# A change to a kernel

A Trainium2 kernel in raw Bass. Each change is traced through the code before it is run; then its result is given, and at the end why.

## The inputs

From the reference program:

~~~python
D_MODEL = 1024
BATCH = 1
SEQ = 512
DEPTH = 2
DEC_BATCH = 8
DEC_SEQ = 16
PAST_LEN = 1024
CHUNK = 64
N_META = 16
Q_BLOCK = 128
EPS = 1e-6
MLA_HEADS = 8
QK_NOPE = 64
QK_ROPE = 32
V_HEAD = 64
Q_LORA = 256
KV_LORA = 128
ROPE_THETA = 10000.0
HG_HEADS = 4
HG_DK = 128
HG_DV = 128
D_FF = 2816
CONV_W = 3
MLA_WIDTH = MLA_HEADS * V_HEAD
HG_KW = HG_HEADS * HG_DK
HG_WIDTH = HG_HEADS * HG_DV
MIX_WIDTH = MLA_WIDTH + HG_WIDTH
IN_WIDTH = Q_LORA + KV_LORA + QK_ROPE + 2 * HG_KW + 2 * HG_WIDTH
kernel_name = 'hymba_mla_hgrn2_convglu_stream_step'
_drawn_inputs = setup_inputs
def setup_inputs(seed: int = 0) -> dict:
    key = jax.random.key(seed)
    ks = jax.random.split(key, 26)
    f32 = jnp.float32
    def nrm(k, shape, scale=1.0):
        return jax.random.normal(k, shape, f32) * scale
    def gain(k, shape):
        return 1.0 + 0.05 * jax.random.normal(k, shape, f32)
    return {
        'x_prompt': nrm(ks[0], (BATCH, SEQ, D_MODEL)),
        'x_sample': nrm(ks[1], (DEC_BATCH, DEC_SEQ, D_MODEL)),
        'cache_kv_latent': nrm(ks[2], (DEPTH, DEC_BATCH, PAST_LEN, KV_LORA)),
        'cache_k_rope': nrm(ks[3], (DEPTH, DEC_BATCH, PAST_LEN, QK_ROPE)),
        'state_hgrn': nrm(ks[4], (DEPTH, DEC_BATCH, HG_HEADS, HG_DK, HG_DV), 0.5),
        'state_ffn_conv': nrm(ks[5], (DEPTH, DEC_BATCH, CONV_W - 1, D_FF)),
        'meta_tokens': nrm(ks[6], (N_META, D_MODEL)),
        'w_in': nrm(ks[7], (DEPTH, D_MODEL, IN_WIDTH), D_MODEL ** -0.5),
        'norm_mix_pre': gain(ks[8], (DEPTH, D_MODEL)),
        'norm_mix_post': gain(ks[9], (DEPTH, D_MODEL)),
        'q_norm': gain(ks[10], (DEPTH, Q_LORA)),
        'kv_norm': gain(ks[11], (DEPTH, KV_LORA)),
        'w_uq': nrm(ks[12], (DEPTH, Q_LORA, MLA_HEADS * (QK_NOPE + QK_ROPE)), Q_LORA ** -0.5),
        'w_uk': nrm(ks[13], (DEPTH, KV_LORA, MLA_HEADS, QK_NOPE), KV_LORA ** -0.5),
        'w_uv': nrm(ks[14], (DEPTH, KV_LORA, MLA_HEADS, V_HEAD), KV_LORA ** -0.5),
        'hg_lower_bounds': 1.0 + 0.1 * jax.random.normal(ks[15], (DEPTH, HG_KW), f32),
        'hg_out_norm': gain(ks[16], (DEPTH, HG_DV)),
        'w_out': nrm(ks[17], (DEPTH, MIX_WIDTH, D_MODEL), MIX_WIDTH ** -0.5),
        'norm_ffn_pre': gain(ks[18], (DEPTH, D_MODEL)),
        'norm_ffn_post': gain(ks[19], (DEPTH, D_MODEL)),
        'w_ffn_up': nrm(ks[20], (DEPTH, D_MODEL, 2 * D_FF), D_MODEL ** -0.5),
        'ffn_conv_w': nrm(ks[21], (DEPTH, CONV_W, D_FF), CONV_W ** -0.5),
        'ffn_conv_b': nrm(ks[22], (DEPTH, D_FF), 0.01),
        'w_ffn_down': nrm(ks[23], (DEPTH, D_FF, D_MODEL), D_FF ** -0.5),
        'final_norm': gain(ks[24], (D_MODEL,)),
    }
def setup_inputs(seed=0):
    import zlib
    import numpy as np
    out = dict(_drawn_inputs(seed))
    spreads = {}
    factors = {'q_norm': 4.356, 'ffn_conv_b': 6.862}
    for name, (base, spread) in spreads.items():
        noise = np.random.default_rng([zlib.crc32(name.encode()), seed]).standard_normal(out[name].shape)
        drawn = base * np.exp(spread * noise) if base else spread * noise
        out[name] = __import__('jax').numpy.asarray(drawn.astype(out[name].dtype))
    for name, factor in factors.items():
        out[name] = (out[name] * factor).astype(out[name].dtype)
    return out
~~~

## The kernel

This version passes the check below. Parts that the changes do not touch are left out, as marked.

~~~python
from contextlib import ExitStack
import numpy as np
import concourse.bass as bass
from concourse import mybir
F32 = mybir.dt.float32
F32R = mybir.dt.float32r
U8 = mybir.dt.uint8
BF16 = mybir.dt.bfloat16
ALU = mybir.AluOpType
ACT = mybir.ActivationFunctionType
AX_X = mybir.AxisListType.X
P = 128
D = 1024
KD = D // P
DEPTH = 2
# ... lines 16 to 20 left out
T = PT + SAMP
# ... lines 22 to 27 left out
HG = 4
FF = 2816
KF = FF // P
FH = KF // 2
# ... lines 32 to 37 left out
W_PIECE = 1024
W_HALF = W_PIECE // 2
# ... lines 40 to 46 left out
NPL = 3
GROUPS = [(0, 2), (2, 6), (6, 10), (10, 14), (14, 18), (18, KF)]
NQ = len(GROUPS)
NS = KF - NPL
G4 = 4
KH = KD // 2
PRODUCTS = 7
B11, B21, T2, T3, T1, T4, B22 = range(PRODUCTS)
LATE = {B11: 1, B21: 0, T2: 1, T3: 0, T1: 0, T4: 1, B22: 0}
PAIRS = (B11, T2, T4)
def group_of(c):
    return next(q for q, (c0, c1) in enumerate(GROUPS) if c0 <= c < c1)
U_PROD, U_PASS, P_CHUNK, P_PASS = {}, {}, {}, {}
_u = _p = P_UP + 2 * NPL
for _q, (_c0, _c1) in enumerate(GROUPS):
    for _c in range(max(_c0, NPL), _c1):
# ... lines 63 to 74 left out
TILES = T_UP + 2 * NPL
C_MIXPRE, C_MIXPOST, C_FFNPRE, C_FFNPOST = 0, 8, 16, 24
C_QN, C_KVN, C_HGN, C_LB0, C_LB1, C_FIN, C_CB, C_CW = 32, 34, 35, 36, 40, 44, 52, 74
NCOL = C_CW + 3 * KF
def build(nc, a):
# ... lines 80 to 83 left out
    with ctx:
        def S(name):
            if name not in sems:
                sems[name] = ctx.enter_context(nc.semaphore(name))
            return sems[name]
        X = sb(ctx, "X", [P, KD, T])
        Y = sb(ctx, "Y", [P, KD, T])
        Hh = sb(ctx, "Hh", [P, KD, T], F32R)
        Hl = sb(ctx, "Hl", [P, KD, T], F32R)
        wraw = sb(ctx, "wraw", [P, RAW, W_PIECE])
        whi = sb(ctx, "whi", [P, SPL, W_PIECE], F32R)
        wlo = sb(ctx, "wlo", [P, SPL, W_PIECE], F32R)
# ... lines 96 to 104 left out
        cols = sb(ctx, "cols", [P, DEPTH, NCOL])
        lbs = sb(ctx, "lbs", [P, DEPTH, 2, HG])
        small = sb(ctx, "small", [P, 4])
        zero, eps, ind = small[:, 0:1], small[:, 1:2], small[:, 2:4]
        mask_f = Y[:, 0:2, 0:P * len(LEVELS) // 2]
        reset_f = Y[:, 2, :]
        ind_f = Y[:, 3, 0:DB]
# ... lines 112 to 164 left out
        s_new = Y[:, 0, PT:T]
        m_new = Y[:, 1, PT:PT + DB]
# ... lines 167 to 184 left out
        cout = sb(ff, "cout", [P, KF, 2 + DB * 2])
        wff = sb(ff, "wff", [P, 2, W_PIECE])
        t23 = sb(ff, "t23", [P, 3, W_HALF])
        t2, t3 = t23[:, 0:2, :], t23[:, 2, :]
# ... lines 189 to 196 left out
        whi_x = sb(ex, "whi_x", [P, W_PIECE], F32R)
        wlo_x = sb(ex, "wlo_x", [P, W_PIECE], F32R)
        ex.close()
        ff.close()
        def chunk_no(l, c):
            return l * NS + c - NPL
        def unit_of(j, i):
            return j // NS * UNITS_L + U_PROD[j % NS + NPL] + i
        def product_of(u):
            return next(((c, u - u0) for c, u0 in U_PROD.items() if u0 <= u < u0 + PRODUCTS), None)
        def piece_of(u):
            q = next((q for q, u0 in U_PASS.items() if u0 <= u < u0 + GROUPS[q][1] - GROUPS[q][0]), None)
            return u if q is None else P_PASS[q] + u - U_PASS[q]
        def raw_slot(p):
            return p % 2 if p < P_UP + 2 * NPL else p % 4
        def raw_of(p):
            return wraw[:, p % 2, :] if raw_slot(p) < 2 else wff[:, p % 2, :]
        def last_unit(p):
            for c, p0 in P_CHUNK.items():
                if p0 <= p < p0 + 2:
                    return U_PROD[c] + (T4, B22)[p - p0]
            return next((U_PASS[q] + p - p0 for q, p0 in P_PASS.items() if p0 <= p < p0 + GROUPS[q][1] - GROUPS[q][0]), p)
        def parts_of(p):
            for c, p0 in P_CHUNK.items():
                if p0 <= p < p0 + 2:
                    return [(S_UP[c // FH] + 2 * (c % FH) + p - p0, 0, W_PIECE, 0)]
            for q, p0 in P_PASS.items():
                c0, c1 = GROUPS[q]
# ... lines 225 to 236 left out
            return [(stored(p), 0, W_PIECE, 0)]
# ... lines 238 to 241 left out
        for _g in range(DEPTH * PIECES):
# ... lines 243 to 249 left out
        for _g in range(DEPTH * UNITS_L):
            if _g % UNITS_L == UNITS_L - 1:
                ring[_g], users[_g] = None, [_g - UNITS_L + 1 + U_PROD[KF - 1] + T1]
# ... lines 253 to 261 left out
        def unit_in(w, x, g):
            if ring[g] is None:
                return x[:, :]
            c = W_HALF * (ring[g] % 2)
            return w[:, ring[g] // 2, c:c + (W_HALF if product_of(g % UNITS_L) else W_PIECE)]
# ... lines 267 to 274 left out
        def pair_in(w, g):
            return w[:, :, :].rearrange("p s c -> p (s c)")[:, W_HALF * ring[g]:W_HALF * ring[g] + W_PIECE]\
                .rearrange("p (a c) -> p a c", a=2)
        def raw_pair(g):
            c, i = product_of(g % UNITS_L)
            j = chunk_no(g // UNITS_L, c)
            if i == B11:
                return raw_of(P_CHUNK[c]).rearrange("p (a c) -> p a c", a=2)
            if i == T2:
                return t23[:, 0:3:2, :] if j % 2 == 0 else t23[:, 1:3, :]
            return (wraw if raw_slot(P_CHUNK[c]) < 2 else wff)[:, :, W_HALF:W_PIECE]
        def raw_unit(g):
# ... lines 287 to 290 left out
            j = chunk_no(g // UNITS_L, c)
            a, v = raw_of(P_CHUNK[c]), raw_of(P_CHUNK[c] + 1)
            return {B11: a[:, 0:W_HALF], B21: a[:, W_HALF:W_PIECE], T2: t2[:, j % 2, :], T3: t3[:, :],
                    T1: v[:, 0:W_HALF], T4: a[:, W_HALF:W_PIECE], B22: v[:, W_HALF:W_PIECE]}[i]
        def raw_ready(g):
            l, u = divmod(g, UNITS_L)
            if not product_of(u):
                return loaded[l * PIECES + piece_of(u)]
            c, i = product_of(u)
            if i in (B11, B21):
                return loaded[l * PIECES + P_CHUNK[c]]
            if i == B22:
# ... lines 303 to 310 stand in the diff
            return l * (KD + 3 * NS) + n + 1
        def dve_took(l, c):
            return l * (NS + (NQ - 2) * KD + 3) + c - NPL + 1 + (group_of(c) - 1) * KD
        def pb(name):
            return ctx.enter_context(nc.psum_tensor(name, [P, 1024], F32))
        G = [pb("G0"), pb("G1")]
        WA, WB = pb("WA"), pb("WB")
        def PS(tt):
            i = tt % TILES
            return WB if i in (2, T_OUT + KD - 3, T_UP + 2) else WA if i in (3, T_UK, T_UP + 3) else \
# ... lines 321 to 339 left out
        for n in range(DEPTH * N_NORM + 1):
# ... lines 341 to 363 left out
        def down_added(l, q, n):
            return l * (NS + (NQ - 2) * KD + 3) + GROUPS[q][1] - NPL + (q - 1) * KD + n + 1
        def s_split(l, i):
            return S_DVE * l + (13, 14, 19, 21)[i]
        S_DVE, S_ACT = 21, KH + 5
# ... lines 369 to 376 left out
        def product_no(l, c, i):
            return chunk_no(l, c) * PRODUCTS + i + 1
        def unit_end(g):
# ... lines 380 to 382 left out
            for q, u0 in U_PASS.items():
                n = GROUPS[q][1] - GROUPS[q][0]
# ... lines 385 to 390 left out
        _i = P_UP + 2 * NPL - 1
        for _u in range(U_PROD[NPL], UNITS_L):
# ... lines 393 to 421 left out
        def hq(h): return Y[:, 4 * (h % 2) + 0, :]
        def hk(h): return Y[:, 4 * (h % 2) + 1, :]
        def hG(h): return Y[:, 4 * (h % 2) + 2, :]
        def hv(h): return Y[:, 4 * (h % 2) + 3, :]
# ... lines 426 to 429 left out
        def xh_slot(i, k):
            return (sq[:, k % 2, :], wff[:, k % 2, 0:T])[i == 2 * DEPTH and k % 4 >= 2]
        def xh_uses_before(i, x, k):
            u, v = 2 * KD * i + KD * x + k, KD * x + k
            if i < 2 * DEPTH or v < 2:
# ... lines 435 to 440 left out
        def cols_of(x):
            return slice(HALF * x, HALF * x + HALF)
# ... lines 443 to 446 left out
        def _(sp):
            def x_in(x, k):
                sp.dma_start(X[:, k, cols_of(x)], a["xT"][k, :, cols_of(x)]).then_inc(S(x_in_at(x, k)[0]), 16)
# ... lines 450 to 455 left out
            def turned_rows(half):
                for i in range(4):
                    sp.dma_start(Y[64:96, 4 * half + i, :], q_turned[32 * i:32 * i + 32, :]).then_inc(S("q_rope"), 16)
# ... lines 459 to 462 left out
            def sum_parts(l, c):
                j, b22 = chunk_no(l, c), a["wstream"][l, S_UP[c // FH] + 2 * (c % FH) + 1][:, W_HALF:W_PIECE]
                if j >= 2:
                    sp.wait_ge(S("w_split"), unit_of(j - 2, T4) + 1)
                sp.dma_start(t2[:, j % 2, :], b22).then_inc(S(f"t2_in{j % 2}"), 16)
                if j:
                    sp.wait_ge(S("w_split"), unit_of(j - 1, T3) + 1)
                sp.dma_start(t3[:, :], b22).then_inc(S("t3_in"), 16)
            for g in range(DEPTH * PIECES):
# ... lines 472 to 483 left out
                if g % PIECES == P_OUT + 2:
# ... lines 485 to 488 left out
                    sp.dma_start(Y[96:100, 0:4, :], a["qrows"][:, 0:4, :]).then_inc(S("rows_first"), 16)
                if g % PIECES == P_OUT + 3:
# ... lines 491 to 495 left out
                    sp.dma_start(Y[96:100, 4:8, :], a["qrows"][:, 4:8, :]).then_inc(S("rows_rest"), 16)
# ... lines 497 to 501 left out
                if p == P_CHUNK[NPL]:
# ... lines 503 to 525 left out
            def y_out(x, k):
                sp.wait_ge(S("y_out" if x else "y_scaled"), k + 1)
                sp.dma_start(a["o_y"][k, :, cols_of(x)], Y[:, k, cols_of(x)]).then_inc(S("out"), 16)
# ... lines 529 to 535 left out
        def _(pool):
# ... lines 537 to 545 left out
            def add_turned(l, half):
# ... lines 547 to 551 left out
                pool.tensor_tensor(q_turned, tmp[:, 0, :], tmp[:, 1, :], ALU.add).then_inc(S("roped"), 1)
            def split_out(l, heads):
                pool.wait_ge(S("tile"), l * TILES + T_UQ)
                for h in heads:
                    n = l * HG + h
                    pool.wait_ge(S("ob"), n + 1)
                    pool.tensor_tensor(Hh[:, 4 + h, :], ob[:, h, :], zero[:, 0:1].broadcast_to([P, T]), ALU.add)\
                        .then_inc(S("ob_hi"), 1)
                    pool.wait_ge(S("ob_hi"), n + 1)
                    pool.tensor_tensor(Hl[:, 4 + h, :], ob[:, h, :], Hh[:, 4 + h, :], ALU.subtract).then_inc(S("ob_split"), 1)
            def normalize(l):
                for u in range(NU):
                    h, j = UNITS[u]
                    n = unit_keys(j)
                    pool.wait_ge(S("inv_sum"), l * NU + u + 1)
                    pp = Pp(h, j)
                    pool.tensor_tensor(pp, pp, mx[:, 4 * (h % 2) + j, 2:3].broadcast_to([P, n]), ALU.mult)\
                        .then_inc(S("probs"), 1)
            def sum_wait(l, c, i):
                pool.wait_ge(S(summed(l, c, i)[0]), summed(l, c, i)[1])
            def sum_t1(l, c):
# ... lines 573 to 587 stand in the diff
                pool.dma_start(t3[:, :], a["wstream"][l, S_UP[c // FH] + 2 * (c % FH) + 1][:, 0:W_HALF],
                               accum_op=ALU.add).then_inc(S("T3"), 16)
            def sum_t4(l, c):
# ... lines 591 to 597 stand in the diff
                        add_turned(l, 0)
                        add_turned(l, 1)
                    decay_state(l, h)
                pool.wait_ge(S("s0_decayed"), HG * (l + 1))
                pool.wait_ge(S("q_rope"), 128 * (l + 1))
                pool.wait_ge(S("kpe"), l + 1)
                for i in range(4):
                    x, r = i // 2, i % 2
                    if l or i:
                        pool.wait_ge(S("qpe"), 4 * l + i)
                    pool.tensor_copy((acc, R)[x][64 + 32 * r:96 + 32 * r, 0:512].rearrange("p (b h t) -> p h b t", h=HM, t=DT),
                                           Y[64:96, :, PT + 64 * x:PT + 64 * x + 64].rearrange("p h (b t) -> p h b t", t=DT))\
                        .then_inc(S("qpe"), 1)
                pool.wait_ge(S("qpe"), 4 * l + 4)
# ... lines 612 to 624 stand in the diff
                return pe.matmul(out, lhsT, rhs, start=start, stop=stop, skip_group_check=True)
            def tr(out, in_):
                n = in_.shape[0]
                return pe.transpose(out, in_, ident[0:n, 0:n])
            def norm_sum(n, ps):
                sem, c = adder[squares(n + 1) - 1]
                pe.wait_ge(S(sem), c)
                mm(bank(ps, 1), ones[:, :], acc[:, cols_of(1)]).then_inc(S("ssum"), 1)
            def norm_sum_a(done, ps):
                pe.wait_ge(S("acc_a"), done)
                mm(bank(ps, 0), ones[:, :], acc[:, cols_of(0)]).then_inc(S("ssum_a"), 1)
            def square_half(i, x, k):
                pe.wait_ge(S("sqh"), 2 * KD * i + KD * x + k + 1)
                mm(bank(WA, x), ones[:, :], xh_slot(i, k)[:, cols_of(x)], k == 0, k == KD - 1).then_inc(S("sqh_summed"), 1)
# ... lines 639 to 680 left out
            def half_tile(tt, chunks, rh, rl, x, part, done):
                for i in range(*part):
# ... lines 683 to 686 left out
                    mm(o, wl, rh[:, k, cols_of(x)], i == 0, False)
                    mm(o, wh, rh[:, k, cols_of(x)], False, False)
                    m = mm(o, wh, rl[:, k, cols_of(x)], False, last)
# ... lines 690 to 730 left out
            def chunk(l, c):
                j, s, q = chunk_no(l, c), c % 2, group_of(c)
                x_, y_, z_ = bank(G[s], 0), bank(G[s], 1), bank(WA, s)
                lo, hi = slice(0, KH), slice(KH, KD)
                a_, b_ = cols_of(0), cols_of(1)
# ... lines 736 to 745 left out
                if c - 2 >= max(GROUPS[q][0], NPL):
                    pe.wait_ge(S("gl"), 2 * (l * KF + c - 2) + 1)
# ... lines 748 to 755 left out
                if c == NPL:
                    pe.wait_ge(S("s_dve"), s_split(l, 0))
                pe.wait_ge(S("act_took"), act_took(l, c, 0))
                product(T2, x_, Sh[:, 1, :, :], Sl[:, 1, :, :], False)
                if c == NPL:
                    pe.wait_ge(S("s_dve"), s_split(l, 1))
                    tt = l * TILES + T_UP + 3
                    pe.wait_ge(S(f"evac{tt % 2}"), slot_use(tt))
                product(T3, z_, Sh[:, 2, :, :], Sl[:, 2, :, :], True)
                if c == NPL:
                    pe.wait_ge(S("s_dve"), s_split(l, 2))
                pe.wait_ge(S("act_took"), act_took(l, c, 1))
                product(T1, x_, Sh[:, 0, :, :], Sl[:, 0, :, :], False)
                pe.wait_ge(S("act_took"), act_took(l, c, 2))
                product(T4, z_, Hh[:, hi, b_], Hl[:, hi, b_], False)
                if c == NPL:
                    pe.wait_ge(S("s_dve"), s_split(l, 3))
                pe.wait_ge(S("dve_took"), dve_took(l, c))
                product(B22, x_, Hh[:, lo, b_], Hl[:, lo, b_], False)
            def down_pass(l, q):
                c0, c1 = GROUPS[q]
                nk = c1 - c0
                def block(n, i, to, x):
# ... lines 779 to 782 left out
                    if n == 0 and x == 0:
                        pe.wait_ge(S("gl"), 2 * (l * KF + c0 + i) + 2)
                    wh, wl, h, m = w_hi_of(g)[:, ws], w_lo_of(g)[:, ws], gh[:, (c0 + i) % G4, :], gl[:, (c0 + i) % G4, :]
                    mm(to, wl, h[:, cols_of(x)], i == 0, False)
                    mm(to, wh, h[:, cols_of(x)], False, False)
                    return mm(to, wh, m[:, cols_of(x)], False, i == nk - 1)
# ... lines 789 to 799 left out
                for n in range(3):
# ... lines 801 to 805 left out
                    elif n != 1:
                        pe.wait_ge(S("gl"), 2 * (l * KF + c1 - 2 + n // 2) + 1)
# ... lines 808 to 918 left out
            def meta_scores(l):
                for h in range(HM):
                    e = mm(G[0][0:META, 512 + META * h:512 + META * h + META], Y[0:100, h, 0:META], KT[0:100, h, 0:META])
                e.then_inc(S("meta_scores"), 1)
            def prompt_scores(l, h):
                for group in ((0, 1), (3, 2)):
                    if h:
                        pe.wait_ge(S("exp"), l * NU + 4 * (h - 1) + max(group) + 1)
                    for j in group:
                        n, ps = unit_keys(j), P_scores(j)
                        cut = 112 if j == 3 else n
                        for c, w in ((0, cut), (cut, n)):
                            if c < w:
                                e = mm(ps[:, c:w], Y[0:100, h, META + P * j:META + P * j + P], KT[0:100, h, c:w])
# ... lines 933 to 1025 left out
            for l in range(DEPTH):
# ... lines 1027 to 1114 left out
                for h in range(HM):
                    e = mm(G[1][:, P * h:P * h + P], wB[:, P * h:P * h + P], Y[0:NOPE, h, PT:T])
# ... lines 1117 to 1192 left out
                for i in range(3, 2 * NPL):
                    tile(t0 + T_UP + i, [(g0 + P_UP + i, k * P, k) for k in range(KD)], Hh, Hl)
                for q, (c0, c1) in enumerate(GROUPS):
                    for c in range(max(c0, NPL), c1):
                        chunk(l, c)
                    down_pass(l, q)
            for x in range(2):
                for k in range(KD):
                    square_half(2 * DEPTH, x, k)
                    if not x and k == 1:
                        norm_sum(DEPTH * N_NORM - 1, WA)
        @block.scalar
        def _(act):
            count, last = {}, []
            def did(ins, name, at=None, by=1):
                count[name] = at or count.get(name, 0) + by
                last[:] = [name]
                ins.then_inc(S(name), by)
# ... lines 1211 to 1218 left out
            act.dma_start(cols[:, :, :], a["cols"]).then_inc(S("cols_in"), 16)
            def x_in(x, ks):
                for k in ks:
                    act.dma_start(X[:, k, cols_of(x)], a["xT"][k, :, cols_of(x)]).then_inc(S(x_in_at(x, k)[0]), 16)
# ... lines 1223 to 1239 left out
            def rstd_half(x, last):
                step(f(R[:, cols_of(x)], bank(WA, x), ACT.Ln, scale=1.0 / D, bias=eps[:, 0:1]))
                did(f(R[:, cols_of(x)], R[:, cols_of(x)], ACT.Exp, scale=-0.5), last)
# ... lines 1243 to 1253 left out
            def square_xh(i, x, k):
                if xh_uses_before(i, x, k) > 0:
                    act.wait_ge(S("sqh_summed"), xh_uses_before(i, x, k))
                did(f(xh_slot(i, k)[:, cols_of(x)], X[:, k, cols_of(x)], ACT.Square), "sqh")
            def high_xh(l, c_w, x, k):
                did(f(Hh[:, k, cols_of(x)], X[:, k, cols_of(x)], ACT.Copy, scale=cols[:, l, c_w + k:c_w + k + 1]), "hh")
# ... lines 1260 to 1267 left out
            def w_high(l, u):
                g = l * UNITS_L + u
                if g >= DEPTH * UNITS_L:
# ... lines 1271 to 1278 left out
            def w_high_two(l, u):
# ... lines 1280 to 1284 left out
                did(f(pair_in(whi, g), raw_pair(g), ACT.Copy), "w_hi", by=2)
# ... lines 1286 to 1293 left out
            for l in range(DEPTH):
                t0, n0 = l * TILES, l * N_NORM
                if l == 0:
                    w_high(0, 0)
                    for x in range(2):
                        for k in range(KD):
                            act.wait_ge(S(x_in_at(x, k)[0]), x_in_at(x, k)[1])
                            high_xh(l, C_MIXPRE, x, k)
                            square_xh(0, x, k)
                            if not x and k in (0, 4):
                                w_high(0, 1 + k // 4)
# ... lines 1305 to 1311 stand in the diff
                rstd_pre(2 * l)
                act.dma_start(wA[:, :], a["wA"][l]).then_inc(S("wA_in"), 16)
                for i in range(2):
                    act.dma_start(S0[:, i, :], a["s0"][l, i]).then_inc(S(f"s0_in{i}"), 16)
                def gates(h):
                    n, th = l * HG + h, t0 + T_HG + 4 * h
                    act.wait_ge(S(f"evac{(th + 1) % 2}"), slot_use(th + 1))
                    if n:
                        act.wait_ge(S("gated"), 2 * n)
                    did(f(hG(h), hk(h), ACT.Sigmoid), "act")
# ... lines 1322 to 1327 left out
                    did(f(hG(h), hG(h), ACT.Ln, scale=lbs[:, l, 1, h:h + 1], bias=lbs[:, l, 0, h:h + 1]), "gl_")
                def q_nope(i):
                    tt = t0 + T_UQ + i
                    act.wait_ge(S("tile"), tt + 1)
                    for h in Q_NOPE[i]:
                        p0 = NOPE * (h % 2)
                        e = f(two(Y[0:NOPE, h, :]), halves(G[tt % 2], p0=p0, p1=p0 + NOPE), ACT.Copy, scale=SCALE)
# ... lines 1335 to 1504 left out
                def out_copy(n, sl, name):
                    tt = t0 + T_OUT + n
                    did(f(two(Y[:, n, :])[:, sl, :], halves(PS(tt))[:, sl, :], ACT.Copy,
                          scale=cols[:, l, C_MIXPOST + n:C_MIXPOST + n + 1]), name, None if name == "evac_a" else slot_use(tt))
# ... lines 1509 to 1573 left out
                w_high(l, P_UP + 3)
                rstd_pre(2 * l + 1)
                def halo(c):
                    step(f(samples(ax[:, c % 2, 2 + PT:EXT], DT + 2)[:, :, 0:2],
                           cout[:, c, 2:2 + DB * 2].rearrange("p (b t) -> p b t", t=2), ACT.Copy))
                def conv_first(c):
                    act.wait_ge(S("ax"), l * KF + c + 1)
                    did(f(cc[:, 0:EXT - 2], ax[:, c % 2, 0:EXT - 2], ACT.Identity, scale=cols[:, l, C_CW + c:C_CW + c + 1],
                          bias=cols[:, l, C_CB + c:C_CB + c + 1]), "silu")
                def carry(c):
# ... lines 1584 to 1590 stand in the diff
                    step(f(d[:, 0:PT], cc[:, 0:PT], ACT.Silu))
                    did(f(samples(d[:, PT:T]), samples(cc[:, 2 + PT:EXT], DT + 2)[:, :, 0:DT], ACT.Silu), "silu")
                def g_high(c):
                    act.wait_ge(S("gl"), 2 * (l * KF + c) + 1)
                    if c >= G4:
                        act.wait_ge(S("down"), down_no(l, group_of(c - G4), KD - 1))
                    did(f(gh[:, c % G4, :], tmp[:, c % 2, :], ACT.Copy), "gh")
                def s_high(to, src, n, scale=1.0):
                    act.wait_ge(S("s_dve"), S_DVE * l + n)
                    did(f(to, src, ACT.Copy, scale=scale), "s_act")
                w_high(l, P_UP + 4)
                for k in range(KH):
                    did(f(Sf[:, 0, k, :], X[:, k, cols_of(1)], ACT.Copy, scale=cols[:, l, C_FFNPRE + k:C_FFNPRE + k + 1]), "s_act")
# ... lines 1604 to 1623 left out
                def chunk(c, pending):
# ... lines 1625 to 1632 left out
                    act.wait_ge(S("ax"), l * KF + c)
# ... lines 1634 to 1639 left out
                    after(T2)
                    did(f(u2, bank(G[s], 0), ACT.Copy), "act_took")
                    highs(l, u0 + T2)
                    if pending is not None:
                        g_high(pending)
                    after(T3)
                    act.wait_ge(S("gl"), 2 * (l * KF + c) - 1)
                    did(f(p7[:, :], bank(WA, s), ACT.Copy), "act_took")
                    highs(l, u0 + T1)
                    highs(l, u0 + T4)
                for q, (c0, c1) in enumerate(GROUPS):
                    for c in range(max(c0, NPL), c1):
                        chunk(c, c - 1 if c > max(c0, NPL) else None)
                    last_c, u0, nk = max(c1 - 1, NPL - 1), U_PASS[q], c1 - c0
                    if q:
                        conv_first(last_c)
                        carry(last_c)
                        highs(l, u0 - 1)
                        silu(last_c)
                    else:
                        highs(l, u0 - 1)
                    g_high(last_c)
                    for n in range(KD):
                        if not q:
                            act.wait_ge(S("down"), down_no(l, q, n))
                            did(f(two(Y[:, n, :]), halves(down_bank(n)), ACT.Copy), "act_took")
                        if not q and n == 3:
                            s_high(Sh[:, 0, :, :], Sf[:, 0, :, :], 18)
                            act.wait_ge(S("tile"), t0 + T_UP + 2 * NPL)
                            for x in range(2):
                                s_high(Hh[:, 2 * x:2 * x + 2, cols_of(1)], s4_part(x), 12, -1.0)
# ... lines 1671 to 1674 left out
                for n in range(3):
                    act.wait_ge(S("dve_took"), down_added(l, NQ - 1, n))
                    square_x(n0 + N_FFNPOST, n, Y[:, n, :])
                    step(f(Y[:, n, :], Y[:, n, :], ACT.Copy, scale=cols[:, l, C_FFNPOST + n:C_FFNPOST + n + 1]))
                w_high(l + 1, 0)
                def scale_y(n, x):
                    did(f(Y[:, n, cols_of(x)], Y[:, n, cols_of(x)], ACT.Copy,
                          scale=cols[:, l, C_FFNPOST + n:C_FFNPOST + n + 1]), "y_b" if x else "act")
                for n in range(3, KD):
# ... lines 1684 to 1689 left out
                    did(f(sq[:, c % 2, cols_of(0)], Y[:, n, cols_of(0)], ACT.Square), "sqa")
                    scale_y(n, 0)
                def ffn_out_b(n):
                    c = squares(n0 + N_FFNPOST) + n
                    act.wait_ge(S("y2"), y2(l, n, 1))
                    act.wait_ge(S(sq_free(c)[0]), sq_free(c)[1])
                    did(f(sq[:, c % 2, cols_of(1)], Y[:, n, cols_of(1)], ACT.Square), "sq")
                def high(x, k):
                    act.wait_ge(S("x"), 4 * KD * l + 2 * KD + KD * x + k + 1)
                    high_xh(l + 1, C_MIXPRE, x, k)
                def square(x, k):
                    act.wait_ge(S("x"), 4 * KD * l + 2 * KD + KD * x + k + 1)
                    square_xh(2 * l + 2, x, k)
                def rstd_end(x):
# ... lines 1704 to 1710 stand in the diff
                    rstd_post_a(2 * l + 2)
                    high(0, 0)
                    square(0, 0)
                    high(0, 1)
                    square(0, 1)
                    ffn_out_b(3)
                    w_high(l + 1, 1)
                    scale_y(3, 1)
                    high(0, 2)
# ... lines 1720 to 1780 left out
            act.wait_ge(S("out"), 16 * (2 * DEPTH + 2 * KD))
        @block.vector
        def _(dve):
            count, last = {}, []
            def did(ins, name, at=None, by=1):
                count[name] = at or count.get(name, 0) + by
                last[:] = [name]
                ins.then_inc(S(name), by)
# ... lines 1789 to 1796 left out
            tt_, ts, stt, cp = (op(k) for k in (dve.tensor_tensor, dve.tensor_scalar, dve.scalar_tensor_tensor,
                                                dve.tensor_copy))
            scan, fill, keep, rmax, rsum, recip, mark = (op(k) for k in (
                dve.tensor_tensor_scan, dve.memset, dve.copy_predicated, dve.reduce_max, dve.reduce_sum,
                dve.reciprocal, dve.engine_nop))
            def step(ins):
                did(ins, "dve")
            def evac(tt, ins):
                did(ins, f"evac{tt % 2}", slot_use(tt))
            step(fill(eps[:, :], EPS))
# ... lines 1807 to 1813 stand in the diff
                if first:
                    if sums(n):
                        dve.wait_ge(S("ssum"), sums(n))
                    did(cp(acc[:, :], sq[:, c % 2, :]), "sq_added")
                else:
                    did(tt_(acc[:, :], acc[:, :], sq[:, c % 2, :], ALU.add), "sq_added")
            def col(l, c):
                return cols[:, l, c:c + 1]
            def split_cq(l):
                for k in range(2):
                    did(stt(tmp[:, k, :], (hv(HG - 2), hk(HG - 2))[k], col(l, C_QN + k), R2[:, :], ALU.mult, ALU.mult), "hf")
                for k in range(2):
                    dve.wait_ge(S("hh"), l * SPLITS + 2 * KD + k + 1)
                    did(tt_(cql[:, k, :], tmp[:, k, :], cqh[:, k, :], ALU.subtract), "hl")
            def rest_of_xh(l, base, c_w, x, k):
                dve.wait_ge(S("hh"), base + KD * x + k + 1)
                did(stt(Hl[:, k, cols_of(x)], X[:, k, cols_of(x)], col(l, c_w + k), Hh[:, k, cols_of(x)],
                        ALU.mult, ALU.subtract), "hl")
# ... lines 1832 to 1835 left out
            def spread(x, n):
                return R[:, cols_of(x)].rearrange("p (a n) -> p a n", a=1).broadcast_to([P, n, HALF])
            def residual(x, k, n=1):
                t_, xs = tmp[:, 0:n, cols_of(x)], X[:, k:k + n, cols_of(x)]
                step(tt_(t_, Y[:, k:k + n, cols_of(x)], spread(x, n), ALU.mult))
                did(tt_(xs, xs, t_, ALU.add), "x", by=n)
            def add_square_a(n, k, done):
                c = squares(n) + k
                dve.wait_ge(S("sqa"), done)
                did(tt_(acc[:, cols_of(0)], acc[:, cols_of(0)], sq[:, c % 2, cols_of(0)], ALU.add), "acc_a")
            def add_square_b(n, k):
                c = squares(n) + k
                dve.wait_ge(S("sq"), c + 1)
                did(tt_(acc[:, cols_of(1)], acc[:, cols_of(1)], sq[:, c % 2, cols_of(1)], ALU.add), "sq_added")
# ... lines 1850 to 1852 left out
            def w_low(l, u):
                g = l * UNITS_L + u
                if g < DEPTH * UNITS_L:
# ... lines 1856 to 1858 left out
                    for i in range(len(to)):
                        did(tt_(to[i], of[i], hi_[i], ALU.subtract), "w_split" if i + 1 == len(to) else "dve")
# ... lines 1861 to 1869 left out
            def w_low_two(l, u):
                g = l * UNITS_L + u
                dve.wait_ge(S("w_hi"), g + 2)
                did(tt_(pair_in(wlo, g), raw_pair(g), pair_in(whi, g), ALU.subtract), "w_split", by=2)
            def hg_diff(l, h, lv):
# ... lines 1875 to 1877 left out
                if m > 1:
                    step(tt_(d1, ref, g1, ALU.subtract))
                did(tt_(d2, g2, ref, ALU.subtract), "D")
# ... lines 1881 to 1915 left out
            for l in range(DEPTH):
                t0, n0 = l * TILES, l * N_NORM
                if l == 0:
# ... lines 1919 to 1937 left out
                    for k in range(KD):
                        rest_of_xh(l, 0, C_MIXPRE, 1, k)
                        if k == 0:
                            dve.wait_ge(S("lb_exp"), 2)
                            step(ts(lbs[:, 1, :, :], lbs[:, 1, :, :], 1.0, None, ALU.add))
                            step(recip(lbs[:, 1, :, :], lbs[:, 1, :, :]))
                            step(fill(lbs[:, 0, 0, :], 0.0))
                            step(fill(lbs[:, 0, 1, :], 1.0))
# ... lines 1946 to 1959 left out
                def gated(h):
                    n = l * HG + h
                    dve.wait_ge(S("sig"), 3 * (n + 1))
                    step(ts(hk(h), hk(h), lbs[:, l, 1, h:h + 1], None, ALU.mult))
# ... lines 1964 to 1966 left out
                    step(scan(hG(h), reset[:, :], hG(h), 0.0, ALU.mult, ALU.add))
# ... lines 1968 to 1975 left out
                def take_nope(i):
                    tt = t0 + T_UQ + i
                    dve.wait_ge(S("tile"), tt + 1)
                    for h in Q_NOPE[i]:
                        p0 = NOPE * (h % 2)
                        e = ts(two(Y[0:NOPE, h, :]), halves(G[tt % 2], p0=p0, p1=p0 + NOPE), SCALE, None, ALU.mult)
# ... lines 1982 to 1985 left out
                def new_state(h):
# ... lines 1987 to 1990 left out
                    did(tt_(s0, s0, WB[:, :].rearrange("p (x a n) -> p a x n", x=2, a=2), ALU.add), "s0_new")
# ... lines 1992 to 2013 left out
                for h in range(HG):
# ... lines 2015 to 2018 left out
                    for i in range(1, LV - 1):
# ... lines 2020 to 2026 left out
                        if i == LV - 2:
                            G_, d = hG(h), DE[:, 0, :]
                            step(tt_(d[:, 0:META], G_[:, META - 1:META].broadcast_to([P, META]), G_[:, 0:META],
                                     ALU.subtract))
                            for lo, hi_, w in ((META, PT, P), (PT, T, DT)):
                                g3 = G_[:, lo:hi_].rearrange("p (b t) -> p b t", t=w)
                                e = tt_(d[:, lo:hi_].rearrange("p (b t) -> p b t", t=w),
                                        g3[:, :, w - 1:w].broadcast_to([P, (hi_ - lo) // w, w]), g3, ALU.subtract)
# ... lines 2035 to 2048 left out
                    if end:
                        step(tt_(kpe[64:96, :], kpe[64:96, :], tmp[64:96, 0, :], ALU.add))
# ... lines 2051 to 2073 left out
                    for j in range(4):
                        dve.wait_ge(S("state"), 5 * n + j + 1)
                        e_ = META + P * (j + 1) - 1
                        did(stt(st[:, j + 1, :], st[:, j, :], DE[:, 1, e_:e_ + 1], WA[:, P * j:P * j + P], ALU.mult, ALU.add), "state")
# ... lines 2078 to 2107 left out
                def take_head(h):
# ... lines 2109 to 2111 left out
                    did(tt_(Hl[rows, h // 2, META:PT], o, Hh[rows, h // 2, META:PT], ALU.subtract), "oa_taken")
# ... lines 2113 to 2136 left out
                did(tt_(p3, s3, by_head(mxm[:, 0, :]), ALU.subtract), "meta_max")
# ... lines 2138 to 2144 left out
                for par in range(2):
# ... lines 2146 to 2148 left out
                    did(tt_(Hl[rows, 0:4, 0:META], o4, Hh[rows, 0:4, 0:META], ALU.subtract), "meta_taken" if par else "dve")
# ... lines 2150 to 2165 left out
                def sample_norm(b):
                    m = ms[:, b % 2, :]
                    dve.wait_ge(S("s_exp"), l * DB + b + 1)
                    step(tt_(m[:, 6:7], m[:, 4:5], m[:, 5:6], ALU.add))
# ... lines 2170 to 2186 left out
                for par in range(2):
# ... lines 2188 to 2190 left out
                    e = tt_(Hl[rows, 0:4, PT:T], o, Hh[rows, 0:4, PT:T], ALU.subtract)
# ... lines 2192 to 2240 left out
                def conv_rest(c):
                    dve.wait_ge(S("silu"), 2 * (l * KF + c) + 1)
                    n_ = EXT - 2
                    for i in (1, 2):
                        did(stt(cc[:, 0:n_], ax[:, c % 2, i:i + n_], col(l, C_CW + i * KF + c), cc[:, 0:n_], ALU.mult, ALU.add),
                            "conv" if i == 2 else "dve")
# ... lines 2247 to 2255 left out
                def plain_v(c):
                    tt = t0 + T_UP + 2 * c + 1
                    d = two(tmp[:, c % 2, :])
                    dve.wait_ge(S("silu"), 2 * (l * KF + c) + 2)
# ... lines 2260 to 2262 left out
                def g_low(c):
                    dve.wait_ge(S("gh"), l * KF + c + 1)
                    did(tt_(gl[:, c % G4, :], tmp[:, c % 2, :], gh[:, c % G4, :], ALU.subtract), "gl")
                def times_v(c):
                    d = tmp[:, c % 2, :]
                    dve.wait_ge(S("silu"), 2 * (l * KF + c) + 2)
                    if group_of(c) == NQ - 1:
                        step(tt_(d, d, R[:, :], ALU.mult))
                    dve.wait_ge(S("product"), product_no(l, c, B22))
                    did(stt(d[:, cols_of(0)], bank(G[c % 2], 0), -1.0, d[:, cols_of(0)], ALU.mult, ALU.mult), "dve")
                    did(stt(d[:, cols_of(1)], p7[:, :], -1.0, d[:, cols_of(1)], ALU.mult, ALU.mult), "gl")
                def s_low(i, to, src, hi_, scale=1.0):
                    dve.wait_ge(S("s_act"), S_ACT * l + KH + i + 1)
                    if scale == 1.0:
                        did(tt_(to, src, hi_, ALU.subtract), "s_dve")
                    else:
                        did(stt(to, src, scale, hi_, ALU.mult, ALU.subtract), "s_dve")
                def s_sum(to, k, x, minus, plus=False):
                    did(stt(to, X[:, k, cols_of(x)], col(l, C_FFNPRE + k), minus, ALU.mult, ALU.add if plus else ALU.subtract),
                        "s_dve")
# ... lines 2283 to 2292 left out
                g_low(0)
# ... lines 2294 to 2298 left out
                g_low(1)
# ... lines 2300 to 2306 left out
                def chunk(c, pending):
# ... lines 2308 to 2317 left out
                    step(tt_(s_[:, 2:2 + HALF], bank(G[s], 1), p1, ALU.add))
                    step(tt_(s_[:, 2:2 + HALF], s_[:, 2:2 + HALF], R[:, cols_of(0)], ALU.mult))
                    if pending is not None:
                        times_v(pending)
                    lows(l, u0 + T2)
                    if pending is not None:
                        g_low(pending)
                    after(T1)
                    dve.wait_ge(S("act_took"), act_took(l, c, 2))
                    did(tt_(p7[:, :], p7[:, :], bank(G[s], 0), ALU.add), "dve_took")
                    lows(l, u0 + T1)
                    after(T4)
                    step(tt_(u2, u2, bank(WA, s), ALU.add))
                    sv = samples(s_[:, 2 + PT:EXT], DT + 2)
                    step(tt_(s_[:, 2 + HALF:2 + PT], u2[:, 0:PT - HALF], R[:, HALF:PT], ALU.mult))
                    did(tt_(sv[:, :, 2:], samples(u2[:, PT - HALF:HALF]), samples(R[:, PT:T]), ALU.mult), "ax")
                for q, (c0, c1) in enumerate(GROUPS):
                    for c in range(max(c0, NPL), c1):
                        chunk(c, c - 1 if c > max(c0, NPL) else None)
                    last_c, u0, nk = max(c1 - 1, NPL - 1), U_PASS[q], c1 - c0
                    lows(l, u0 - 2)
                    if q:
                        conv_rest(last_c)
# ... lines 2341 to 2346 stand in the diff
                        s_low(2, Sl[:, 0, :, :], Sf[:, 0, :, :], Sh[:, 0, :, :])
                        for x in range(2):
                            s_low(3 + x, Hl[:, 2 * x:2 * x + 2, cols_of(1)], s4_part(x),
# ... lines 2350 to 2356 stand in the diff
                            if q == 1:
                                dve.wait_ge(S("act_took"), down_copied(l, n))
                            y = Y[:, n, :]
                            did(tt_(two(y), two(y), halves(down_bank(n)), ALU.add), "dve_took")
                            if q == NQ - 2:
                                step(tt_(y, y, R[:, :], ALU.mult))
                            if q == NQ - 1:
                                add_square(n0 + N_FFNPOST, n, n == 0)
                        if q < NQ - 1 and nk * (n + 1) % 8 == 0:
                            lows(l, u0 + nk * (n + 1) // 8 - 1)
                split_to[0] = 0
                w_low(l + 1, 0)
                for n in range(3, KD):
                    dve.wait_ge(S("half_a"), AH * l + n + 1)
                    did(tt_(Y[:, n, cols_of(0)], Y[:, n, cols_of(0)], bank(half_bank(n, 0), 0), ALU.add), "y2")
# ... lines 2372 to 2374 left out
                def ffn_out_b(n):
                    dve.wait_ge(S("down"), down_no(l, NQ - 1, n))
                    did(tt_(Y[:, n, cols_of(1)], Y[:, n, cols_of(1)], bank(half_bank(n, 1), 1), ALU.add), "y2")
# ... lines 2378 to 2381 left out
                if l + 1 == DEPTH:
# ... lines 2383 to 2432 left out
            residual(0, 4, 2)
            ffn_out_b(KD - 2)
            add_square_b(n0 + N_FFNPOST, KD - 3)
            residual(0, 6, 2)
            add_square_b(n0 + N_FFNPOST, KD - 2)
            ffn_out_b(KD - 1)
            add_square_b(n0 + N_FFNPOST, KD - 1)
            dve.wait_ge(S("rstd"), n0 + N_FFNPOST + 1)
            residual(1, 0)
            residual(1, 1)
# ... lines 2443 to 2449 stand in the diff
            scaled_b(KD - 1)
            residual(1, 6, 2)
            out_a(2)
            out_a(4)
            out_a(6)
            dve.wait_ge(S("rstd_end"), 2)
            for k in range(KD):
                did(stt(Y[:, k, cols_of(1)], X[:, k, cols_of(1)], col(0, C_FIN + k), R[:, cols_of(1)],
                        ALU.mult, ALU.mult), "y_out")
def layouts(x):
# ... lines 2460 to 2479 left out
    for l in range(DEPTH):
        up = x["w_ffn_up"][l]
        av = np.stack([up[:, :FF].reshape(D, KF, P), up[:, FF:].reshape(D, KF, P)], 2).reshape(D, 2 * FF)
        uq = blocks(x["w_uq"][l][:, uq_cols])
        parts = [blocks(x["w_in"][l][:, in_cols]),
                 uq.reshape(2, 4, P, 256).transpose(0, 2, 1, 3).reshape(2, P, W_PIECE),
                 blocks(x["w_out"][l])]
        for hf in range(2):
            parts.append(blocks(av[:, hf * 2 * FH * P:(hf + 1) * 2 * FH * P]))
            dn = x["w_ffn_down"][l][hf * FH * P:(hf + 1) * FH * P].reshape(FH, P, KD, P)
            parts.append(dn.transpose(2, 0, 1, 3).reshape(FH, 8, P, P).transpose(0, 2, 1, 3).reshape(FH, P, W_PIECE))
        stream.append(np.concatenate(parts, 0))
    ins["wstream"] = np.stack(stream)
    ins["wA"] = np.concatenate([x["w_uk"].reshape(DEPTH, KL, 512), x["w_uv"].reshape(DEPTH, KL, 512)], 2)
    ins["wB"] = x["w_uk"].transpose(0, 3, 2, 1).reshape(DEPTH, NOPE, 1024)
    ins["ckT"] = x["cache_kv_latent"].transpose(0, 1, 3, 2)
    ins["cpe"] = x["cache_k_rope"].transpose(0, 1, 3, 2)
    ins["ctok"] = x["cache_kv_latent"].reshape(DEPTH, DB, PC, P, KL).transpose(0, 1, 3, 2, 4).reshape(DEPTH, DB, P, PAST)
    ins["s0"] = x["state_hgrn"].transpose(0, 2, 3, 1, 4).reshape(DEPTH, HG, P, DB * P)
    ins["cst"] = x["state_ffn_conv"].transpose(0, 3, 1, 2).reshape(DEPTH, KF, P, DB * 2).transpose(0, 2, 1, 3)\
        .reshape(DEPTH, P, KF * DB * 2)
# ... lines 2501 to 2503 left out
    pack = np.concatenate([
# ... lines 2505 to 2507 left out
        both(x["final_norm"].reshape(KD, P)), col(x["ffn_conv_b"]), x["ffn_conv_w"].reshape(DEPTH, CONV * KF, P)], 1)
    ins["cols"] = pack.transpose(2, 0, 1)
# ... lines 2510 to 2532 left out
OUTS = {
    "o_y": (KD, P, T), "o_kv": (DEPTH, P, T), "o_kpe": (DEPTH, ROPE, T), "o_pst": (DEPTH, HG, P, P),
    "o_sst": (DEPTH, HG, P, DB * P), "o_conv": (DEPTH, P, KF, 2 + DB * 2),
}
def kernel(**inputs):
# ... lines 2538 to 2547 left out
    kv, kpe, conv = r["o_kv"], r["o_kpe"], r["o_conv"]
    conv = conv.transpose(0, 2, 1, 3).reshape(DEPTH, FF, 2 + DB * 2)
    sst = r["o_sst"].reshape(DEPTH, HG, P, DB, P).transpose(0, 3, 1, 2, 4)
    def rows(v):
        v = v.transpose(0, 2, 1)
        return v[:, None, :PT], v[:, PT:].reshape(DEPTH, DB, DT, -1)
    (pkv, skv), (ppe, spe) = rows(kv), rows(kpe)
    out = (y[:, META:PT].T[None], y[:, PT:].T.reshape(DB, DT, D), pkv, ppe, r["o_pst"][:, None],
           conv[:, :, :2].transpose(0, 2, 1)[:, None], skv, spe, sst,
           conv[:, :, 2:].reshape(DEPTH, FF, DB, 2).transpose(0, 2, 3, 1))
    return tuple(np.ascontiguousarray(o) for o in out)
~~~

## The check

Each version is built for the chip and then run in the instruction-level simulator with its race detector on. The run must end, and the outputs must be finite and agree with the reference within bounds. A version can fail by a data race, a semaphore race, a deadlock, NaN or inf, wrong values, a read of memory that it has not written, or a refusal by the build. The simulator fills memory that was never written with NaN and refuses most reads of bytes that still belong to an earlier tile.

## Change 1, to the kernel above

~~~diff
--- before.py
+++ after.py
@@ -303,8 +303,7 @@
                 return loaded[l * PIECES + P_CHUNK[c] + 1]
             return summed(l, c, i)
         def summed(l, c, i):
-            j = chunk_no(l, c)
-            return ("T3", 16 * (j + 1)) if i == T3 else ("T", 16 * (3 * j + {T1: 1, T2: 2, T4: 3}[i]))
+            return {T1: "T1", T2: "T2", T3: "T3", T4: "T4"}[i], 16 * (chunk_no(l, c) + 1)
         def act_took(l, c, i):
             return l * (KD + 3 * NS) + KD + 3 * (c - NPL) + i + 1
         def down_copied(l, n):
@@ -573,15 +572,13 @@
                 v = raw_of(P_CHUNK[c] + 1)
                 name, n = loaded[l * PIECES + P_CHUNK[c] + 1]
                 pool.wait_ge(S(name), n)
-                if c > NPL:
-                    sum_wait(l, c - 1, T4)
                 pool.dma_start(v[:, 0:W_HALF], a["wstream"][l, S_UP[c // FH] + 2 * (c % FH)][:, 0:W_HALF],
-                               accum_op=ALU.add).then_inc(S("T"), 16)
+                               accum_op=ALU.add).then_inc(S("T1"), 16)
             def sum_t2(l, c):
                 j, v = chunk_no(l, c), raw_of(P_CHUNK[c] + 1)
                 pool.wait_ge(S(f"t2_in{j % 2}"), 16 * (j // 2 + 1))
                 sum_wait(l, c, T1)
-                pool.dma_start(t2[:, j % 2, :], v[:, 0:W_HALF], accum_op=ALU.add).then_inc(S("T"), 16)
+                pool.dma_start(t2[:, j % 2, :], v[:, 0:W_HALF], accum_op=ALU.add).then_inc(S("T2"), 16)
             def sum_t3(l, c):
                 j = chunk_no(l, c)
                 pool.wait_ge(S("t3_in"), 16 * (j + 1))
@@ -591,7 +588,9 @@
                 j, w = chunk_no(l, c), raw_of(P_CHUNK[c])
                 pool.wait_ge(S("w_split"), unit_of(j, B21) + 1)
                 sum_wait(l, c, T2)
-                pool.dma_start(w[:, W_HALF:W_PIECE], t2[:, j % 2, :], accum_op=ALU.add).then_inc(S("T"), 16)
+                if c > NPL:
+                    sum_wait(l, c - 1, T4)
+                pool.dma_start(w[:, W_HALF:W_PIECE], t2[:, j % 2, :], accum_op=ALU.add).then_inc(S("T4"), 16)
             for l in range(DEPTH):
                 for h in range(HG):
                     if h + 1 == HG:
@@ -612,13 +611,15 @@
                 normalize(l)
                 split_out(l, range(HG))
                 sum_t1(l, NPL)
+                sum_t3(l, NPL)
                 sum_t2(l, NPL)
                 for c in range(NPL, KF):
-                    sum_t3(l, c)
+                    if c + 1 < KF:
+                        sum_t1(l, c + 1)
                     sum_t4(l, c)
                     if c + 1 < KF:
-                        sum_t1(l, c + 1)
                         sum_t2(l, c + 1)
+                        sum_t3(l, c + 1)
         @block.tensor
         def _(pe):
             def mm(out, lhsT, rhs, start=True, stop=True):
@@ -1305,7 +1306,7 @@
                             if not x and k == 1:
                                 x_in(1, range(0, KD, 2))
                             if not x and k == 5:
-                                act.wait_ge(S("lbd"), 1)
+                                act.wait_ge(S("conv"), 1)
                                 did(f(lbs[:, 1, 0, :], lbs[:, 0, 0, :], ACT.Exp, scale=-1.0), "lb_exp")
                                 did(f(lbs[:, 1, 1, :], lbs[:, 0, 0, :], ACT.Exp), "lb_exp")
                 w_high(l, SPL)
@@ -1584,7 +1585,7 @@
                     step(f(cout[:, c, :].rearrange("p (b t) -> p b t", t=2),
                            samples(ax[:, c % 2, PT - DT:EXT], DT + 2)[:, :, DT:DT + 2], ACT.Copy))
                 def silu(c):
-                    act.wait_ge(S("conv"), l * KF + c + 1)
+                    act.wait_ge(S("conv"), 1 + l * KF + c + 1)
                     k, d = l * KF + c, tmp[:, c % 2, :]
                     if k >= 2:
                         act.wait_ge(S("gl"), 2 * k - 2)
@@ -1704,7 +1705,7 @@
                     act.wait_ge(S("sqh_summed"), 4 * KD * DEPTH + KD * (x + 1))
                     rstd_half(x, "rstd_end")
                 def scale_out(x, k):
-                    act.wait_ge(S("y_raw"), KD * x + k + 1)
+                    act.wait_ge(S("s_dve"), S_DVE * DEPTH + KD * x + k + 1)
                     did(f(Y[:, k, cols_of(x)], Y[:, k, cols_of(x)], ACT.Copy, scale=cols[:, 0, C_FIN + k:C_FIN + k + 1]),
                         "y_scaled")
                 if l + 1 < DEPTH:
@@ -1807,7 +1808,7 @@
             step(fill(Am[:, :], 0.0))
             step(fill(G[1][:, 256:512], 0.0))
             dve.wait_ge(S("cols_in"), 16)
-            did(tt_(lbs[:, 0, 0, :], cols[:, 0, C_LB1:C_LB1 + HG], cols[:, 0, C_LB0:C_LB0 + HG], ALU.subtract), "lbd")
+            did(tt_(lbs[:, 0, 0, :], cols[:, 0, C_LB1:C_LB1 + HG], cols[:, 0, C_LB0:C_LB0 + HG], ALU.subtract), "conv")
             def add_square(n, k, first):
                 c = squares(n) + k
                 dve.wait_ge(S("sq"), c + 1)
@@ -2341,6 +2342,7 @@
                         lows(l, u0 - 1)
                         times_v(last_c)
                     else:
+                        g_low(last_c)
                         lows(l, u0 - 1)
                         for k in range(KH):
                             s_sum(Sf[:, 0, k, :], KH + k, 1, Sf[:, 0, k, :])
@@ -2350,7 +2352,8 @@
                                   Hh[:, 2 * x:2 * x + 2, cols_of(1)], -1.0)
                     if q == NQ - 1:
                         did(mark(), "R_used")
-                    g_low(last_c)
+                    if q:
+                        g_low(last_c)
                     for n in range(KD if q < NQ - 1 else 3):
                         if q:
                             dve.wait_ge(S("down"), down_no(l, q, n))
@@ -2443,7 +2446,7 @@
             residual(1, 2, 2)
             def out_a(k):
                 dve.wait_ge(S("rstd_end"), 1)
-                did(tt_(Y[:, k:k + 2, cols_of(0)], X[:, k:k + 2, cols_of(0)], spread(0, 2), ALU.mult), "y_raw", by=2)
+                did(tt_(Y[:, k:k + 2, cols_of(0)], X[:, k:k + 2, cols_of(0)], spread(0, 2), ALU.mult), "s_dve", by=2)
             scaled_b(KD - 3)
             residual(1, 4, 2)
             out_a(0)
~~~

### Trace

1. The hunks in order.
- `summed`: the shared semaphore `T` becomes `T1`, `T2`, `T4` beside `T3`, all at 16*(j+1).
- `sum_t1`: loses its wait on T4(c-1) and increments `T1`. `sum_t2` increments `T2`.
- `sum_t4`: gains the T4(c-1) wait and increments `T4`.
- Pool loop: the head is now T1, T3, T2 of NPL. Each trip is T1(c+1), T4(c), T2(c+1), T3(c+1).
- ScalarE `lb_exp` waits on `conv` 1 in place of `lbd` 1. `silu` waits one higher.
- `scale_out` waits on `s_dve` above S_DVE*DEPTH in place of `y_raw`.
- DVE: the `lbd` increment becomes `conv`.
- DVE: `g_low(last_c)` for q=0 moves ahead of `lows(l, u0 - 1)`.
- DVE: `out_a` increments `s_dve` by 2.

2. Can two DMAs share one new semaphore in flight? T1(c) is waited for by `sum_wait(l, c, T1)` in `sum_t2(c)`, which Pool meets before `sum_t1(c+1)`. T2(c) is waited for in `sum_t4(c)`, before `sum_t2(c+1)`. T4(c-1) is waited for before T4(c). For T3, `sum_parts` waits for the split of T3(j-1) before it refills `t3`, and `sum_t3` waits on `t3_in`. The Trainium skill's DMA page warns that two DMAs in flight on one semaphore can satisfy a wait early. Within a layer these waits exclude that. At c = NPL in layer 1 there is no T4(c-1) wait, and the order rests on long cross-engine chains between the layers, some of them left out.

3. The counts. j = chunk_no runs 0, 1, 2, ..., 39 over both layers (NS = 19 gives 0..37, KF-1 in layer 1 gives 37). The last count is therefore 38*16 = 608, correcting the 39. Each semaphore receives one 16 per chunk, so 16*(j+1) is exact.

4. The `conv` count. The first increment gives 1, and `lb_exp` waits for 1. `conv_rest` then adds 1 per chunk, so chunk k is done at k+2. The new wait `1 + l * KF + c + 1` equals k+2. The DVE emits the `lbs` subtraction before any chunk, so the value 1 can only be the subtraction. Closed for the printed waits.

5. The `s_dve` tail. Two layers end at 42. `out_a(0)` gives 44, then 46, 48 and 50. `scale_out(0, k)` waits for 43+k, so k=0 and k=1 both pass at 44 and k=7 passes at 50. The layer waits are at most `s_split(1, 3)` = 42. Closed by `by=2` with these numbers.

6. The memory behind the early T1(c+1). It writes `v[:, 0:W_HALF]` of piece P_CHUNK[c+1]+1 after `pool.wait_ge(S(name), n)` on its load. T4(c) reads t2[j%2] and writes the upper half of chunk c's first piece. These are different raw slots, so there is no overlap. What remains is whether that load can arrive before T4(c) has been issued.

7. Slot reuse inside a group. From P_UP+6 on there are four raw slots, p % 4. Put B = P_UP+6. Group 0 has no product chunk (NPL = 3) and a pass of two pieces. If pieces follow the unit order, pass 0 holds B, B+1; chunk 3 holds B+2, B+3; chunk 4 holds B+4, B+5; chunk 5 holds B+6, B+7. T1(4) needs B+5, whose slot B+1 held; that is a pass 0 unit, split before chunk 3. T1(5) needs B+7, whose slot B+3 held, last used by B22(3). The trip c=4 issues T1(5) before T4(4), and B22(3) precedes both. The first trips run.

8. The group boundary. Pass 1 has four pieces, B+8..B+11, and chunk 6 holds B+12, B+13. The trip c=5 issues T1(6) first, and this waits for B+13. That slot was held by B+9, and `last_unit` of a pass piece is `U_PASS[q] + p - p0`, here U_PASS[1]+1. Can this unit be split before T4(5)? `w_split` is one counter compared with `unit_of(...) + 1`, so it counts units in order. The lines `lows(l, u0 - 2)` and `lows(l, u0 - 1)` with u0 = U_PASS[q] show that the products of the last chunk stand directly before the pass.

9. The consequence is a chain.
- The load of B+13 needs the slot released by the split of U_PASS[1]+1.
- That split follows the split of T4(5).
- The T4(5) split is gated by `raw_ready`, which is `summed(l, 5, T4)`, so it needs the DMA of `sum_t4(l, 5)`.
- Pool issues that DMA only after `sum_t1(l, 6)`, and Pool is blocked in its wait on B+13.

Even B+10 reuses the slot of B+6, whose `last_unit` is T4(5), so the sync queue already stops three pieces before B+13. The old order issued `sum_t4(c)` before `sum_t1(c+1)` and had no such cycle.

10. Does anything break the cycle? The assignments of `P_CHUNK` and `P_PASS` and the sync engine's load waits are partly left out. `_u = _p = P_UP + 2 * NPL` starts both counters together in one loop over groups. `raw_slot` fixes the reuse distance at 4 pieces. Splitting ahead through the ring does not help, because the look-ahead is still in unit order. Only next-group pieces laid before the pass pieces would avoid it, and no printed line suggests this.

11. The moved `g_low(2)` at q=0. The DVE waits for `gh` 3, and ScalarE runs `highs(l, u0 - 1)` before `g_high(2)`. If those highs needed a load whose slot awaits a DVE split behind `g_low`, this would be a second cycle. The reach of `highs` is left out, so this stays open. Bytes: `gl[:, 2]` is written after `gh[:, 2]`, and the order of the values is unchanged.

12. The early T3. T3(c+1) is issued after T2(c+1), and its `t3_in` needs the split of T3(c). That split is ahead of T4(c) in unit order and T4(c) is already issued, so it makes no cycle.

13. Ranking. The semaphore renames and offsets close. The hoisted `sum_t1(l, c + 1)` at c=5 waits on a load that depends on T4(5), which sits behind it on the same queue. On the piece order that the counters imply, this holds on every schedule, so the forecast is a deadlock at the first group boundary of layer 0. The remaining doubt is the piece order that is left out.

Verdict before the run: it deadlocks (chance of passing: 15 in 100).

### Result

The version deadlocked.

~~~text
DeadlockException: Deadlock detected!
simulate(): machine quiescent with 5 timeline(s) still parked — deadlock:
  Core 0: DVE waits for ACT, ACT waits for PL, PL waits for SP, SP waits for DVE.
  Core 0: DVE is stuck at I-21697 (EventSemaphore, just before kernel.py:1796): w_hi (Sem220) is 57 and must be >= 58. ACT I-16384 (Activation, kernel.py:1217) would add 1, but comes 1 instruction after I-16383, where ACT is stuck; 240 more instructions would add to it.
  Core 0: ACT is stuck at I-16383 (EventSemaphore, just before kernel.py:1217): T4 (Sem150) is 32 and must be >= 48. PL I-1008 (DMACopy, kernel.py:593) would add 16, but comes 2 instructions after I-1004, where PL is stuck; 35 more instructions would add to it.
  Core 0: PL is stuck at I-1004 (DMACopy, kernel.py:575): w_in1 (Sem102) is 416 and must be >= 432. SP I-251 (DMACopy, kernel.py:506) would add 16, but comes 7 instructions after I-241, where SP is stuck; 67 more instructions would add to it.
  Core 0: SP is stuck at I-241 (DMACopy, kernel.py:506): w_split (Sem105) is 57 and must be >= 58. DVE I-21698 (TensorTensor, kernel.py:1796) would add 1, but comes 1 instruction after I-21697, where DVE is stuck; 240 more instructions would add to it.
  Core 0: PE is stuck at I-5283 (EventSemaphore, just before kernel.py:626): act_took (Sem212) is 15 and must be >= 16. ACT I-16399 (Activation, kernel.py:1217) would add 1, but comes 9 instructions after I-16383, where ACT is stuck; 114 more instructions would add to it.
~~~

## Trying a fix

Steps 8 and 9 found this fault. ACT lacks `T4` 48, the sum of chunk 5. PL sits in `sum_t1(0, 6)` on `w_in1` 432, ahead of `sum_t4(0, 5)`; SP and DVE close the cycle. A repair can issue T4 before T1 wherever `c + 1` starts a group.

~~~diff
--- before.py
+++ after.py
@@ -615,8 +615,11 @@
                 sum_t2(l, NPL)
                 for c in range(NPL, KF):
-                    if c + 1 < KF:
+                    ahead = c + 1 < KF and group_of(c + 1) == group_of(c)
+                    if ahead:
                         sum_t1(l, c + 1)
                     sum_t4(l, c)
                     if c + 1 < KF:
+                        if not ahead:
+                            sum_t1(l, c + 1)
                         sum_t2(l, c + 1)
                         sum_t3(l, c + 1)
~~~

At each group boundary T4(c) is issued first, so the pass pieces can be split and their slots released. Inside a group the early T1 reuses a slot last used by B22(c-1) or a finished pass, and the trips for chunks 3 and 4 already ran. Counts stay 16 per chunk. The left-out sync placement and the renamed tail semaphores could still hide a later fault, but the printed arithmetic closes. Chance of passing: 86 in 100.

The patched version passed the check.

The run confirms that the patched version ends with right values in the simulator; it was not run on a chip. The patch cures the fault. It gives up the early T1 at the four boundaries of each layer, where `c + 1` is 6, 10, 14 or 18, and keeps the other fourteen. The renamed semaphores, the T3 of NPL issued ahead of its T2 and the moved `g_low` passed only together, so none is proven alone.

## Why change 1 failed

The rule that decides the case comes from the code and the message: a queue cannot pass its own blocked wait. The first kernel was protected because `sum_t4(l, c)` always stood before `sum_t1(l, c + 1)`, so no load that T1 awaited could depend on a T4 not yet issued. A chip would hang too, because the cycle consists of real semaphore waits.

The trace in hindsight. The forecast before the run was right, and steps 8 and 9 decided it.

Step 3 first let j run to 39; the true range is 0..37, last count 608, as the step itself corrected.

Steps 7 to 10 inferred the piece order, whose assignments are partly left out, from printed lines, and the result bears it out. Step 11's doubt about the moved `g_low` and step 2's gap at NPL in layer 1 stayed open. The patched version keeps both pieces of code, so neither fails the simulator's check. Step 12 calls T3(c+1) early, but it follows T2(c+1) in the first kernel too. T3 moves ahead of T2 only at the head of each layer, for chunk NPL, a case that step 12 does not examine and that the patched version keeps.

To carry over. When a blocking wait for a later load is hoisted above a DMA on the same queue, check in every trip, the group boundaries included, whether that load, or a load queued ahead of it, needs a buffer slot whose release depends on the DMA now behind the wait.
